# A change to a kernel

A Trainium2 kernel in raw Bass. Each change is traced through the code before it is run; then its result is given, and at the end why.

## The inputs

From the reference program:

~~~python
D_MODEL = 2048
BATCH = 1
SEQ = 256
DEPTH = 1
DEC_BATCH = 8
DEC_SEQ = 8
PAST_LEN = 2048
PAGE_SIZE = 128
NORM_EPS = 1e-6
RWKV_HEAD_DIM = 64
RWKV_WIDTH = D_MODEL // 2
RWKV_HEADS = RWKV_WIDTH // RWKV_HEAD_DIM
W_LORA = 96
A_LORA = 96
G_LORA = 256
RWKV_PROJ = 3 * RWKV_WIDTH + W_LORA + A_LORA + G_LORA
RWKV_GN_EPS = 64e-5
V_DIM = 128
MLA_WIDTH = D_MODEL - RWKV_WIDTH
MLA_HEADS = MLA_WIDTH // V_DIM
Q_LORA = 512
KV_LORA = 256
NOPE_DIM = 128
ROPE_DIM = 64
ROPE_THETA = 10000.0
MLA_SCALE = (NOPE_DIM + ROPE_DIM) ** -0.5
Q_BLOCK = 128
IN_PROJ = RWKV_PROJ + Q_LORA + KV_LORA + ROPE_DIM
MIX_WIDTH = RWKV_WIDTH + MLA_WIDTH
MEM_TOKENS = 256
MEM_HEADS = 4
MEM_HEAD_DIM = 128
MEM_WIDTH = MEM_HEADS * MEM_HEAD_DIM
MEM_SCALE = MEM_HEAD_DIM ** -0.5
N_GROUPS = 4
EXPERTS_PER_GROUP = 8
N_EXPERTS = N_GROUPS * EXPERTS_PER_GROUP
TOP_K = 2
EXPERT_FF = 512
MOE_BLOCK = 128
kernel_name = "hymba_rwkv7_mla_hmoe_step"
F32 = jnp.float32
~~~

The reference program's inputs, by name, type and shape:

~~~text
x_prompt: float32 [1, 256, 2048]
x_sample: float32 [8, 8, 2048]
mem_prompt: float32 [1, 256, 2048]
cache_kv_latent: float32 [1, 160, 128, 256]
cache_k_rope: float32 [1, 160, 128, 64]
cache_mem_k: float32 [1, 8, 256, 4, 128]
cache_mem_v: float32 [1, 8, 256, 4, 128]
state_rwkv: float32 [1, 8, 16, 64, 64]
state_rwkv_shift: float32 [1, 8, 3520]
page_table: int32 [8, 16]
ln_mix_g: float32 [1, 2048]
w_in: float32 [1, 2048, 4352]
rwkv_mu: float32 [1, 3520]
rwkv_w0: float32 [1, 1024]
rwkv_w_w2: float32 [1, 96, 1024]
rwkv_a0: float32 [1, 1024]
rwkv_w_a2: float32 [1, 96, 1024]
rwkv_w_g2: float32 [1, 256, 1024]
rwkv_k_k: float32 [1, 1024]
rwkv_k_a: float32 [1, 1024]
rwkv_r_k: float32 [1, 16, 64]
rwkv_gn_g: float32 [1, 1024]
rwkv_gn_b: float32 [1, 1024]
mla_q_norm_g: float32 [1, 512]
mla_w_qb: float32 [1, 512, 1536]
mla_kv_norm_g: float32 [1, 256]
mla_w_kvb: float32 [1, 256, 2048]
w_out: float32 [1, 2048, 2048]
ln_mem_g: float32 [1, 2048]
mem_norm_g: float32 [1, 2048]
w_mq: float32 [1, 2048, 512]
w_mk: float32 [1, 2048, 512]
w_mv: float32 [1, 2048, 512]
w_mo: float32 [1, 512, 2048]
ln_moe_g: float32 [1, 2048]
w_router_c: float32 [1, 2048, 4]
b_router_c: float32 [1, 4]
w_router_f: float32 [1, 2048, 32]
b_router_f: float32 [1, 32]
w_gate: float32 [1, 32, 2048, 512]
w_up: float32 [1, 32, 2048, 512]
w_down: float32 [1, 32, 512, 2048]
final_norm_g: float32 [2048]
~~~

## The kernel

This version passes the check below. Parts that the changes do not touch are left out, as marked.

~~~python
import math
from contextlib import ExitStack
import concourse.bass as bass
import numpy as np
from concourse import mybir
F32 = mybir.dt.float32
I32 = mybir.dt.int32
ALU = mybir.AluOpType
ACT = mybir.ActivationFunctionType
AX = mybir.AxisListType
D = 2048
DT = D // 128
SEQ, NB, ND = 256, 8, 8
TILE = (128, 128, NB * ND)
T = sum(TILE)
# ... lines 16 to 31 left out
CH = 32
SUB = 16
NCH = SEQ // CH
HP = 8
# ... lines 36 to 56 left out
        at, n = TABLE_AT[name]
# ... lines 58 to 107 left out
        at, n = VECTOR_AT[name]
        return self.vectors[:, at:at + n]
    def table(self, name):
        at, n = TABLE_AT[name]
        return self.tables_sb[:, at:at + n]
def load_front(nc, d, S):
    with ExitStack() as ctx:
# ... lines 115 to 120 left out
        cleared = sem("cleared"); rows_in = sem("vec_in"); x_in = [sem(f"x_in{i}") for i in range(3)]; prev_in = sem("prev_in"); tables_in = sem("tables_in"); ident_in = sem("ident_in")
# ... lines 122 to 127 left out
        at = [128 * i for i in range(3)]
        hT, xT = S.mix, S.xT
        squares = [S.xh[:, :, :].rearrange("p t n -> p (t n)")[:, D * e:D * e + D] for e in (0, 1, 0)]
        with nc.Block() as block:
# ... lines 132 to 184 left out
            def _(act):
# ... lines 186 to 191 left out
                for name, n in VECTORS[1:]:
                    r = VECTOR_AT[name][0]
                    src = d['rwkv_r_k'][0].rearrange("h n -> (h n)") if name == 'r_k' else d[names[name]][0]
# ... lines 195 to 223 left out
            def _(dve):
                def scale(i):
# ... lines 226 to 254 left out
                src = p_v[:, 0:224].rearrange("p (t b) -> p t b", b=8)
# ... lines 256 to 266 left out
def project_in(nc, d, S, outs):
    total = len(IN_TILES)
    MIXED = [s for s, (t, _, _) in enumerate(IN_TILES) if t < 28]
    with ExitStack() as ctx:
# ... lines 271 to 279 left out
        PAIR = 3 * T + E_W
        part = lambda i, n: lora[:, 2 * PAIR + T * i:2 * PAIR + T * i + n]
        cum, einv, bb = ([lora[:, PAIR * e + T * i:PAIR * e + T * i + T] for e in range(2)] for i in range(3))
# ... lines 283 to 290 left out
        high, low, done = sem("high"), sem("low"), sem("done"); parked = sem("xT_parked"); lora_in = sem("lora_in")
# ... lines 292 to 295 left out
        dst = [S.r[:, t, :] for t in range(8)] + [S.k[:, t, :] for t in range(8)] + [S.v[:, t, :] for t in range(8)] + [xw[:, 1, :], xa[:, :], xw[:, 2, :], xw[:, 3, :]] \
# ... lines 297 to 302 left out
        with nc.Block() as block:
# ... lines 304 to 455 left out
            def _(dve):
# ... lines 457 to 467 left out
                def front(j):
# ... lines 469 to 473 left out
                    dve.tensor_tensor_scan(cum[e], S.table("carry"), S.lw[:, j, :], 0.0, ALU.mult, ALU.add).then_inc(cum_made, 1)
                    dve.wait_ge(kp_part, j + 1)
                    dve.tensor_tensor(S.kp[:, j, :], S.kp[:, j, :], S.k[:, j, :], ALU.mult).then_inc(kp_made, 1)
# ... lines 477 to 479 left out
                    dve.scalar_tensor_tensor(nrm, S.r[:, j, :], r_k[:, j:j + 1], S.kp[:, j, :], ALU.mult, ALU.mult).then_inc(nrm_made, 1)
# ... lines 481 to 506 left out
                for s, (t, c, m) in enumerate(IN_TILES):
# ... lines 508 to 518 left out
                    elif t % 2:
                        dve.wait_ge(done, s + 1)
                        dve.wait_ge(other, t - 28)
                        dve.tensor_copy(dst[t], bank[0:m, 0:T]).then_inc(other, 1)
# ... lines 523 to 525 left out
                        finish_front(starts[s - 3])
FULL = HP * T
CHAIN = [(1, 0), (2, 3), (4, 5), (6, 7)] + [(0, 0)] * 5
FIN_ROUND = 4
# ... lines 530 to 545 stand in the diff
        if c == FIN_ROUND:
            uses += [(("fin", 0), "A"), (("fin", 1), "A")]
        if c >= FIN_ROUND and c < HP:
            uses.append((("cen", c - FIN_ROUND), "VA"))
# ... lines 550 to 570 left out
def rwkv_heads(nc, d, S, outs, sb):
    with ExitStack() as ctx:
# ... lines 573 to 576 left out
        at = {n: sum(w for _, w in names[:i]) for i, (n, _) in enumerate(names)}
        S.arena = sb("rw_arena", [128, sum(w for _, w in names)])
        S.at_X, S.at_solve = at["X"], at["solve"]
        eall = S.eall
        def flat(n, off, w):
            return S.arena[:, at[n] + off:at[n] + off + w]
# ... lines 583 to 585 left out
        rho, be, ka, al, bend = r, a, S.kp, S.al, lw
        pairs = lambda x: x.rearrange("p (m h n) -> p m h n", h=2, n=64)
        Ak = pairs(flat("epos", 0, 2048)); lower = flat("st_in", 0, 2048).rearrange("p (u z s) -> p u z s", z=2, s=CH); D_ = flat("tmp", 1536, 1024).rearrange("p (s u) -> p s u", s=CH)
        AkS = flat("epos", 2048, 256).rearrange("p (j n) -> p j n", j=HP)
        alflat = S.al.rearrange("p t n -> p (t n)"); aflat = S.a.rearrange("p t n -> p (t n)"); vflat = S.v.rearrange("p t n -> p (t n)"); lwflat = S.lw.rearrange("p t n -> p (t n)"); kpflat = S.kp[:, :, :].rearrange("p j t -> p (j t)")
        TN = alflat[:, 0:2048].rearrange("p (u z c) -> p u z c", z=4, c=SUB); TNS = alflat[:, 2048:2304].rearrange("p (j n) -> p j n", j=HP)
        W = {"be": flat("X", 0, 4096), "ke": S.arena[:, at["bb"]:at["bb"] + 4096]}
        WS = {"be": flat("X", 4096, 768).rearrange("p (j n) -> p j n", j=HP), "ke": kpflat[:, 0:768].rearrange("p (j n) -> p j n", j=HP)}
        units = {f: x.rearrange("p (m h n) -> p m h n", h=2, n=128) for f, x in W.items()}
        sides = {f: x.rearrange("p (m h z t) -> p m h z t", h=2, z=4, t=CH)[:, :, :, 0:4:3, :] for f, x in W.items()}
# ... lines 596 to 598 left out
        b_exp = vflat[:, 0:HP * 288].rearrange("p (j b n) -> p j b n", j=HP, b=4); k_exp = lwflat[:, 0:HP * 288].rearrange("p (j b n) -> p j b n", j=HP, b=4)
        Dl = flat("solve", 0, 3168).rearrange("p (b x) -> p b x", b=6)[:, :, 0:16 * CH].rearrange("p b (t s) -> p b t s", s=CH); tri = flat("solve", 0, CH * CH).rearrange("p (t s) -> p s t", t=CH)
        Tm = flat("solve", 3168, 1536).rearrange("p (b c s) -> p b c s", b=6, c=SUB); prod = flat("extra", 0, 512)
        DSm = flat("tmp", 2560, 256).rearrange("p (j s b) -> p j s b", j=HP, s=8); DSc = flat("tmp", 2816, 256).rearrange("p (s m) -> p s m", s=8)
# ... lines 603 to 614 stand in the diff
        st_out = [S.st_out, flat("einv", 0, 512)]
        bank = [ctx.enter_context(nc.psum_tensor(f"hb{i}", [128, 512], F32)) for i in range(8)]
        USES = head_uses()
        AT = {n: i for i, (n, _) in enumerate(USES)}
        count = lambda e, i: sum(e in x for _, x in USES[:i + 1])
        B = lambda n: bank[AT[n] % 8]
        filled = sem("rw_filled"); emptied = {"V": sem("rw_emptied_v"), "A": sem("rw_emptied_a")}
        names = ["bend_made", "kend_made", "cleared", "DS_summed", "laid", "multiplied", "solved", "turned_back", "lower_made", "tns_made", "spread_made", "Rk_masked", "exp_made", "R_exp_made", "mt_eye", "mts_eye", "g2_in", "biased", "g_maxed", "g_inverted", "scaled", "fin_out"]
        (bend_made, kend_made, cleared, DS_summed, laid, multiplied, solved, turned_back, lower_made, tns_made, spread_made, Rk_masked, exp_made, R_exp_made, mt_eye, mts_eye, g2_in, biased, g_maxed, g_inverted, scaled, fin_out) = (sem("rw_" + n) for n in names)
# ... lines 624 to 629 left out
        cut = lambda x, p: x.rearrange("p (j t) -> p j t", j=2 if p < 4 else HP)
# ... lines 631 to 635 left out
        def front_ends(eng, q):
            e = eall[:, 4 * q:4 * q + 4, :, :]
            for dst, src, made in ((bend, be, bend_made), (kend, ka, kend_made)):
                eng.tensor_tensor(pv(dst, q), pv(src, q), e[:, :, 0, :].unsqueeze(3).to_broadcast([128, 4, NCH, CH]), ALU.mult)
                eng.tensor_tensor(sv(dst, q), sv(src, q), e[:, :, 1, :].unsqueeze(3).to_broadcast([128, 4, NB, ND]), ALU.mult).then_inc(made, 1)
        full_of = lambda eng, n: eng.wait_ge(filled, AT[n] + 1)
        empty_of = lambda eng, e, n: eng.wait_ge(emptied[e], count(e, AT[n]))
        with nc.Block() as block:
            @block.sync
            def _(sp):
                def load(p):
                    for jj in range(2):
                        for h in range(2):
                            sp.dma_start(st_in[p][64 * jj:64 * jj + 64, :, 64 * h:64 * h + 64], state[:, 4 * p + 2 * jj + h, :, :].rearrange("b v k -> v b k")).then_inc(st_loaded[p], 16)
                full_of(sp, ("off", 1))
                load(0)
# ... lines 652 to 657 stand in the diff
                for j in range(HP):
                    sp.wait_ge(emptied["A"], count("A", AT[("st", j, 1)]))
                    for h in range(2):
                        sp.dma_start(state_out[:, 2 * j + h, :, :].rearrange("b v k -> v b k"), st_out[j % 2][64 * h:64 * h + 64, :].rearrange("v (b k) -> v b k", b=NB)).then_inc(st_stored[j % 2], 16)
# ... lines 662 to 667 left out
            def _(pool):
                pool.memset(DSc, 0.0).then_inc(cleared, 1)
                pool.memset(flat("solve", 3168, 1440), 0.0).then_inc(cleared, 1)
                pool.wait_ge(cleared, 2)
# ... lines 672 to 682 stand in the diff
                        empty_of(pool, "A", ("Rk", q, h))
# ... lines 684 to 697 stand in the diff
                    js = slice(4 * u, 4 * u + 4)
                    pool.tensor_tensor(mts[:, js, :, 0:64], eye.to_broadcast([128, 4, NB, 64]), eall[:, js, 1, :].unsqueeze(3).to_broadcast([128, 4, NB, 64]), ALU.mult).then_inc(mts_eye, 1)
# ... lines 700 to 707 stand in the diff
                empty_of(pool, "V", ("KS", 1))
                sample_R("ke", k_exp)
            @block.tensor
            def _(pe):
                def both(m, q, lhs, rhs):
                    for h in range(2):
                        free(pe, (m, q, h))
                    for jj in range(4):
                        j = 4 * q + jj
                        for i in range(2):
                            for x, h in ((0, 0), (1, 1), (1, 0), (0, 1)):
                                hk, t = slice(64 * h, 64 * h + 64), slice(128 * i + 64 * x, 128 * i + 64 * x + 64)
                                ins = pe.matmul(B((m, q, h))[64 * x:64 * x + 64, 128 * jj + 64 * i:128 * jj + 64 * i + 64], lhs[hk, j, t], rhs[hk, j, t], start=True, stop=True)
                                if jj == 3 and i == 1 and (x, h) in ((1, 0), (0, 1)):
                                    ins.then_inc(filled, 1)
                def sample(n, lhs, rhs):
                    free(pe, n)
                    for j in range(HP):
                        for x in range(2):
                            for h in range(2):
                                hk, t = slice(64 * h, 64 * h + 64), slice(SEQ + 32 * x, SEQ + 32 * x + 32)
                                ins = pe.matmul(B(n)[64 * h + 32 * x:64 * h + 32 * x + 32, 32 * j:32 * j + 32], lhs[hk, j, t], rhs[hk, j, t], start=True, stop=True)
                    ins.then_inc(filled, 1)
                def turn(f, n, x):
# ... lines 732 to 734 left out
                            ins = pe.transpose(B((f, n))[:, 128 * m:128 * m + 128], x[:, 2 * n + m // 2, 128 * (m % 2):128 * (m % 2) + 128], ident)
                    else:
                        for j in range(HP):
                            for h in range(2):
                                hk = slice(64 * h, 64 * h + 64)
                                ins = pe.matmul(B((f, n))[hk, 64 * j:64 * j + 64], x[hk, j, SEQ:T], ident[hk, hk], start=True, stop=True)
# ... lines 741 to 754 stand in the diff
                        pe.wait_ge(bend_made, 2)
                    if n[0] in pair and n[1] == "S":
                        sample(n, *pair[n[0]])
                    elif n[0] in pair and n[2] == 0:
                        both(n[0], n[1], *pair[n[0]])
# ... lines 760 to 766 stand in the diff
                        for h in range(2):
                            for x in range(2):
                                xx, o = slice(64 * x, 64 * x + 64), 16 * (2 * (m - 8 * u) + h)
                                ins = pe.matmul(B(("off", u))[xx, o:o + 16], lower[xx, 2 * m + h, :, :].rearrange("p z s -> p (z s)"), Bt[xx, 2 * m + h, :], start=True, stop=True)
                    ins.then_inc(filled, 1)
# ... lines 772 to 775 left out
                for u in range(2):
# ... lines 777 to 783 left out
                    ins.then_inc(filled, 1)
                Zs = units["be"]
                def by_pairs(n, j, lhs):
                    free(pe, (n, j))
                    for i in range(2):
                        for h in range(2):
                            for x in range(2):
                                xx, o = slice(64 * x, 64 * x + 64), 128 * (2 * i + h)
                                ins = pe.matmul(B((n, j))[xx, o:o + 128], lhs(xx, 2 * j + i, h), Zs[xx, 2 * j + i, h, :], start=True, stop=True)
                    ins.then_inc(filled, 1)
                def by_samples(n, u, lhs):
                    free(pe, (n, u))
                    for jj in range(4):
                        for g in range(4):
                            gg = slice(32 * g, 32 * g + 32)
                            ins = pe.matmul(B((n, u))[gg, 96 * jj:96 * jj + 96], lhs[gg, 4 * u + jj, :], WS["be"][gg, 4 * u + jj, :], start=True, stop=True)
                    ins.then_inc(filled, 1)
# ... lines 801 to 803 left out
                for j in range(HP):
                    empty_of(pe, "V", ("join", j // 4))
                    by_pairs("Z", j, lambda p, m, h: TN[p, 2 * m + h, :, :].rearrange("p z c -> p (z c)"))
# ... lines 807 to 820 stand in the diff
                        for jj in range(4):
                            m = 2 * (4 * q + jj) + i
                            for h in range(2):
                                for g in range(4):
                                    gg, lo = slice(32 * g, 32 * g + 32), 32 * (g % 2)
# ... lines 826 to 831 stand in the diff
                        free(pe, ("N", q, g))
                    for jj in range(4):
                        for i in range(2):
                            m = 2 * (4 * q + jj) + i
                            o = 128 * jj + 64 * i
                            for h in range(2):
                                for g in range(4):
                                    gg = slice(32 * g, 32 * g + 32)
                                    ins = pe.matmul(B(("N", q, g))[64 * h:64 * h + 64, o:o + 64], units["ke"][gg, m, h, 32:96], rows["v"][gg, m, 64 * h:64 * h + 64], start=True, stop=True)
                                    if (jj, i, h) == (3, 1, 1):
                                        ins.then_inc(filled, 1)
                for q in range(2):
                    for x in range(2):
                        free(pe, ("Yl", q, x))
                    for jj in range(4):
                        for i in range(2):
                            m = 2 * (4 * q + jj) + i
                            o = 128 * jj + 64 * i
                            for x, h in ((1, 1), (0, 0), (0, 1), (1, 0)):
                                hk, xx = slice(64 * h, 64 * h + 64), slice(64 * x, 64 * x + 64)
                                ins = pe.matmul(B(("Yl", q, x))[hk, o:o + 64].rearrange("p (z t) -> p z t", z=2), rows["v"][xx, m, 64 * h:64 * h + 64], sides["ke"][xx, m, h, :, :], start=True, stop=True)
                                if (jj, i) == (3, 1) and x != h:
                                    ins.then_inc(filled, 1)
                def maps(j):
# ... lines 856 to 860 left out
                    ins.then_inc(filled, 1)
                    for n in range(2):
                        free(pe, ("mts", j, n))
                    for n in range(2):
# ... lines 865 to 867 left out
                        ins.then_inc(filled, 1)
                def states(j):
# ... lines 870 to 872 left out
                    if j == 0:
                        pe.wait_ge(exp_made, 8)
                        pe.wait_ge(R_exp_made, 2)
                    for n in range(2):
                        for h in range(2):
                            gg, hk = slice(64 * h + 32 * n, 64 * h + 32 * n + 32), slice(64 * h, 64 * h + 64)
                            pe.matmul(B(("st", j, n))[hk, 0:288], rowsS["v"][gg, j, :], k_exp[gg, j, :, :].rearrange("p b n -> p (b n)"), start=True, stop=False)
                    for n in range(2):
                        empty_of(pe, "V", ("mts", j, n))
                        for b in range(4):
                            for h in range(2):
                                hk = slice(64 * h, 64 * h + 64)
                                ins = pe.matmul(B(("st", j, n))[hk, 72 * b:72 * b + 72], sig0[j % 2][hk, 64 * (4 * n + b):64 * (4 * n + b) + 64], mts[hk, j, 4 * n + b, :], start=False, stop=(b == 3))
                        ins.then_inc(filled, 1)
                pe.wait_ge(exp_made, 4)
                pe.wait_ge(R_exp_made, 1)
                def chain(c):
                    free(pe, ("ch", c))
                    empty_of(pe, "V", ("ch", c - 1) if c >= 2 else ("MR", 1, 1, 3))
                    if c == 1:
                        empty_of(pe, "A", ("N", 1, 3))
# ... lines 894 to 900 stand in the diff
                    if c == 1:
                        empty_of(pe, "A", ("Yl", 1, 1))
                    for j in range(HP):
                        for h in range(2):
                            hk = slice(64 * h, 64 * h + 64)
                            ins = pe.matmul(B(("yp", c))[hk, CH * j:CH * j + CH], S.nn[hk, c - 1, j, :], rho[hk, j, CH * c:CH * c + CH], start=True, stop=True)
                    ins.then_inc(filled, 1)
                sg = S.sg
                gate_w = lambda t, j: w_g2[:, t, 128 * j:128 * j + 128]
                def gates(j):
# ... lines 911 to 914 left out
                    ins.then_inc(filled, 1)
                def finals():
                    empty_of(pe, "V", ("ch", NCH - 1))
                    for u in range(2):
# ... lines 919 to 921 left out
                        ins.then_inc(filled, 1)
                def centre(p):
# ... lines 924 to 928 left out
                    pe.matmul(B(("cen", p))[:, :], S.table("centre"), piece(y, p), start=True, stop=True).then_inc(filled, 1)
                def spread(p):
# ... lines 931 to 934 left out
                    ins.then_inc(filled, 1)
                def inverses(p):
# ... lines 937 to 941 left out
                    ins.then_inc(filled, 1)
# ... lines 943 to 973 left out
            def _(act):
                done = lambda ins: ins.then_inc(emptied["A"], 1)
                def plain(n):
# ... lines 977 to 983 stand in the diff
                        done(act.copy(tok[n[0]][:, 512 * n[1]:512 * n[1] + 512], src))
                    elif n[1] < 4:
                        done(act.copy(units[n[0]][:, 4 * n[1]:4 * n[1] + 4, :, 32:96], src.rearrange("p (m h n) -> p m h n", h=2, n=64)))
                    else:
                        done(act.copy(WS[n[0]][:, :, 0:64], src.rearrange("p (j n) -> p j n", n=64)))
# ... lines 989 to 995 stand in the diff
                for z in range(4):
                    act.activation(TN[:, :, z, :], Nt, ACT.Copy, scale=quarter[:, z:z + 1]).then_inc(spread_made, 1)
                for n in range(5):
                    plain(("ke", n))
# ... lines 1000 to 1021 left out
                def state(j):
                    if j >= 2:
                        act.wait_ge(st_stored[j % 2], 32 * (j // 2))
                    for n in range(2):
                        full_of(act, ("st", j, n))
                        src = B(("st", j, n))[:, 0:288].rearrange("p (b n) -> p b n", b=4)
# ... lines 1028 to 1035 left out
                act.wait_ge(cleared, 5)
                for c in range(HP + 1):
# ... lines 1038 to 1051 left out
                    if c == 1:
                        act.wait_ge(exp_made, 8)
                        act.wait_ge(R_exp_made, 2)
# ... lines 1055 to 1061 left out
                roots(4)
            @block.vector
            def _(dve):
                done = lambda ins: ins.then_inc(emptied["V"], 1)
# ... lines 1066 to 1093 stand in the diff
                    k_[0] += 1
                    dve.tensor_tensor(tmp, known, coefficients, ALU.mult).then_inc(multiplied, 1)
                    dve.wait_ge(multiplied, k_[0])
                    return dve.tensor_reduce(dst, tmp, AX.X, ALU.add)
                for t in range(1, SUB):
                    n, w = (6, 8) if t < 8 else (2, SUB)
                    part = prod[:, 0:n * w * w].rearrange("p (b c s) -> p b c s", b=n, c=w)[:, :, 0:t, 0:t]
                    solve(t, Tm[:, 0:n, 0:t, t], Dl[:, 0:n, t, 0:t].unsqueeze(2).to_broadcast([128, n, t, t]), Tm[:, 0:n, 0:t, 0:t], part).then_inc(solved, 1)
                    if t >= 2 and pending:
                        evict(pending.pop(0))
                    dve.wait_ge(solved, t)
                for n in pending:
# ... lines 1106 to 1112 stand in the diff
                spread_off(0)
                dve.transpose(Ts, Tm[:, 2:6, 0:8, 0:8].rearrange("p b c t -> p c b t")).then_inc(turned_back, 1)
                spread_off(1)
                dve.wait_ge(turned_back, 3)
                dve.tensor_tensor(TNS.rearrange("p j (b t) -> p j b t", b=4), Ts[:, :, 0:HP].rearrange("p c j -> p j c").unsqueeze(2).to_broadcast([128, HP, 4, 8]),
                                  S.table("own4").unsqueeze(1).unsqueeze(3).to_broadcast([128, HP, 4, 8]), ALU.mult).then_inc(tns_made, 1)
# ... lines 1119 to 1123 left out
                        ins = dve.scalar_tensor_tensor(o, B(("join", u))[:, 0:256].rearrange("p (u c) -> p u c", c=SUB), quarter[:, z + 1:z + 2], o, ALU.mult, ALU.add)
                    done(ins)
                for j in range(1, HP, 2):
                    full_of(dve, ("Z", j))
# ... lines 1128 to 1133 stand in the diff
                    full_of(dve, ("K", j))
                    o = W["ke"][:, 512 * j:512 * j + 512]
                    done(dve.tensor_tensor(o, o, B(("K", j))[:, :], ALU.add))
                for u in range(2):
# ... lines 1138 to 1154 stand in the diff
                    done(dve.tensor_tensor(o, o, B(("ch", c))[:, :], ALU.add))
                def output(c):
                    full_of(dve, ("yp", c))
                    o = y[:, :, CH * c:CH * c + CH]
# ... lines 1159 to 1165 left out
                def normalise(p):
# ... lines 1167 to 1171 left out
                    js = (2 * p, 2 * p + 1) if p < 4 else range(HP)
# ... lines 1173 to 1177 left out
                    dve.wait_ge(scaled, 2 * p + len(js))
# ... lines 1179 to 1205 left out
def mla_project(nc, d, S, outs):
    with ExitStack() as ctx:
# ... lines 1208 to 1230 left out
        at = {output: k for k, output in enumerate(outputs)}
        with nc.Block() as block:
            @block.sync
            def _(sp):
# ... lines 1235 to 1239 left out
                for i, n in enumerate(TILE):
                    sp.wait_ge(tok_copied, 2 * (i + 1))
                    for o, src in ((0, S.c_tok), (1, S.kp_tok)):
                        dst = outs[2 + o][0, 0, 128 * i:128 * i + 128, :] if i < 2 else outs[8 + o][0].rearrange("b t n -> (b t) n")
# ... lines 1244 to 1401 left out
def mla_prompt(nc, d, S):
    with ExitStack() as ctx:
# ... lines 1404 to 1412 left out
        with nc.Block() as block:
# ... lines 1414 to 1460 left out
            def _(dve):
# ... lines 1462 to 1466 left out
                def largest(g):
                    i, w = GROUPS[g][0], 128 * (GROUPS[g][0] + 1)
                    dve.wait_ge(scored, g + 1)
                    src = p_s[g % 2][:, :].rearrange("p (x n) -> p x n", x=4)
# ... lines 1471 to 1520 left out
    S.pages = sb("page_numbers", [1, NB * NPG], I32)
    S.lat = [sb(f"lat{i}", [128, NPG, KVL]) for i in range(NBUF)]; S.rope = [sb(f"rope{i}", [128, NPG, ROPE]) for i in range(NBUF)]
    S.table_in = S.semaphore(nc, "page_table_in"); S.sp_in = [S.semaphore(nc, f"pages_in_sp{i}") for i in range(NBUF)]; S.pool_in = [S.semaphore(nc, f"pages_in_pool{i}") for i in range(NBUF)]
# ... lines 1524 to 1527 left out
        for cache, dst, which in loads:
# ... lines 1529 to 2047 left out
        S.wmo_in = [sem(f"wmo_in{i}") for i in range(4)]
# ... lines 2049 to 2204 left out
    before = sum(n for _, _, n in S.still_parts[g][:k])
    at, first, n = S.still_parts[g][k]
    sp.dma_start(at[:, FF * first:FF * first + FF * n], w_granule(d, 4 + g % 2, STILLS[g // 2])[:, FF * before:FF * before + FF * n]).then_inc(S.still_in[g], 16)
def still_tile(S, g, t):
    for at, first, n in S.still_parts[g]:
# ... lines 2210 to 2212 left out
def memory_out_and_route(nc, d, S):
    T = S.T
    with ExitStack() as ctx:
# ... lines 2216 to 2219 left out
        w_router, bias, xT, ident = S.w_router, S.router_bias, S.xT, S.ident
# ... lines 2221 to 2235 left out
        before = S.tables_sb[:, TABLE_W - 128:TABLE_W]
# ... lines 2237 to 2246 left out
        with nc.Block() as block:
# ... lines 2248 to 2353 left out
            def _(dve):
# ... lines 2355 to 2369 left out
                uses = {6: 0, 7: 1, 8: 2, 10: 3, 11: 4, 12: 5, 14: 6, 15: 7}
# ... lines 2371 to 2442 left out
def experts(nc, d, S, ident):
    with ExitStack() as ctx:
# ... lines 2445 to 2462 left out
        halves = S.x2_dram.rearrange("t (h n) -> (t h) n", h=2)
# ... lines 2464 to 2698 left out
def combine(nc, d, S, outs):
    with ExitStack() as ctx:
# ... lines 2701 to 2705 left out
        with nc.Block() as block:
            @block.sync
            def _(sp):
                for i, n in enumerate(TILE):
# ... lines 2710 to 2712 left out
                    dst = outs[0][0, 128 * i:128 * i + 128, :] if i < 2 else outs[1].rearrange("b t n -> (b t) n")
                    sp.dma_start(dst, y[i][0:n, :]).then_inc(stored, 16)
                sp.wait_ge(stored, 48)
            @block.scalar
            def _(act):
                act.activation(ss[:, 0, 3:4], S.eps[:, :], ACT.Sqrt).then_inc(squared, 1)
                for i, n in enumerate(TILE):
# ... lines 2720 to 2723 left out
                    act.activation(ss[0:n, i, 1:2], ss[0:n, i, 0:1], ACT.Sqrt, bias=S.eps[0:n, :], scale=1.0 / D).then_inc(root, 1)
# ... lines 2725 to 2727 left out
                act.activation(y[2][0:n, D // 2:], gained[0:n, :], ACT.Copy, scale=ss[0:n, 2, 2:3]).then_inc(ready[1], 1)
# ... lines 2729 to 2740 left out
def build(nc, d, outs):
    with ExitStack() as ctx:
        sb = lambda n, s, t=F32: ctx.enter_context(nc.sbuf_tensor(n, s, t))
        sem = lambda n: ctx.enter_context(nc.semaphore(n))
        S = Shared()
        S.T = T
        S.x2_dram = nc.dram_tensor("x2_dram", [T, D], F32).ap()
        S.xT_dram = nc.dram_tensor("xT_dram", [128, DT * T], F32).ap()
        S.tables_sb = sb("tables_sb", [128, TABLE_W]); S.vectors = sb("vectors", [128, 256]); S.eps = sb("eps", [128, 1])
        S.ident = S.table("ident")
        S.slot_of = sb("slot_of", [128, 2 * SL]); S.no_row = sb("no_row", [128, 1]); S.row_base = sb("row_base", [128, 1]); S.row_of = sb("row_of", [128, 3, NE, 4])
        S.pos_of = sb("pos_of", [128, 3, NE + 1]); S.most = sb("most", [128, 1], I32); S.shift = sb("shift", [128, 1])
        S.shifted = sem("shifted"); S.w_in = [sem(f"w_in_e{g}") for g in range(6)]
        low = sb("low", [128, 3 * D]); S.low_row = low
        at = [0]
# ... lines 2756 to 2761 left out
        S.qa, S.kv, S.kr, S.k, S.sg, S.st_out = part(128, 4, T), part(128, 2, T), part(64, T), part(128, 8, T), part(128, 2, T), part(128, 512)
        at[0] = 0
        S.mem_kT, S.mem_v, S.mem_q = part(128, MEMH, MEM), part(128, 2, 512), part(128, MEMH, T)
        S.mem_o = S.tables_sb[:, TABLE_AT["centre"][0]:TABLE_AT["centre"][0] + MEMH * T].rearrange("p (h n) -> p h n", h=MEMH)
        S.o_lat = low[:, 0:2 * MH * T].rearrange("p (c h n) -> p c h n", c=2, h=MH)
        S.probT_s = low[:, 2 * MH * T:2 * MH * T + 1024].rearrange("p (j n) -> p j n", j=8)
        S.h3 = low[:, :].rearrange("p (i t q) -> p i t q", i=3, t=DT)
        with ExitStack() as c1:
            sb1 = lambda n, s, t=F32: c1.enter_context(nc.sbuf_tensor(n, s, t))
            mix = sb1("mix", [128, DT, T])
# ... lines 2772 to 2779 stand in the diff
                    S.prev = sb3("mix_prev", [128, 28, NB]); S.raw_in = [S.semaphore(nc, f"raw_in{i}") for i in range(RAWS)]
                    load_front(nc, d, S)
                    project_in(nc, d, S, outs)
                with ExitStack() as c3:
# ... lines 2784 to 2790 left out
            with ExitStack() as c2:
                sb2 = lambda n, s, t=F32: c2.enter_context(nc.sbuf_tensor(n, s, t))
# ... lines 2793 to 2827 left out
def kernel(**inputs):
# ... lines 2829 to 2836 left out
    outs = [nc.dram_tensor(f"out_{i}_dram", shape, F32, kind="ExternalOutput").ap() for i, shape in enumerate(OUTPUTS)]
# ... lines 2838 to 2840 left out
~~~

## The check

Each version is built for the chip and then run in the instruction-level simulator with its race detector on. The run must end, and the outputs must be finite and agree with the reference within bounds. A version can fail by a data race, a semaphore race, a deadlock, NaN or inf, wrong values, a read of memory that it has not written, or a refusal by the build. The simulator fills memory that was never written with NaN and refuses most reads of bytes that still belong to an earlier tile.

## Change 1, to the kernel above

~~~diff
--- before.py
+++ after.py
@@ -530,16 +530,16 @@
 GATES = [(), (0,), (1,), (2,), (3,), (4,), (5, 6), (7,), ()]
 def head_uses():
     uses = []
-    uses += [(("DS",), "V"), (("D", 0), "A"), (("D", 1), "A")]
+    uses += [(("D", h, 0), "AV") for h in range(2)] + [(("DS",), "V")] + [(("D", h, 1), "AV") for h in range(2)]
     both = lambda m, q, e: [((m, q, h), e) for h in range(2)]
     turns = lambda f, *ns: [((f, n), "A") for n in ns]
     uses += both("Rb", 0, "V") + turns("v", 0, 1) + both("Rb", 1, "V") + turns("v", 2, 3) + [(("Rb", "S"), "V")] + turns("v", 4) + turns("al", 0)
-    uses += both("Ak", 0, "V") + turns("al", 1, 2) + both("Ak", 1, "V") + turns("al", 3, 4) + [(("Ak", "S"), "V")]
+    uses += turns("al", *range(1, 5))
     uses += both("Rk", 0, "A") + turns("be", 0, 1) + both("Rk", 1, "A") + turns("be", 2, 3) + [(("Rk", "S"), "V")] + turns("be", 4)
     uses += [(("off", u), "V") for u in range(2)] + turns("ke", *range(5)) + [(("join", u), "V") for u in range(2)]
     uses += [(("Z", j), "AV"[j % 2]) for j in range(HP)] + [(("ZS", u), "AV"[u]) for u in range(2)]
-    uses += [(("K", j), "V") for j in range(HP)] + [(("KS", u), "V") for u in range(2)]
-    uses += [(("MR", q, i, g), "V") for q in range(2) for i in range(2) for g in range(4)]
+    maps_and_responses = lambda q: [(("MR", q, i, g), "V") for i in range(2) for g in range(4)]
+    uses += maps_and_responses(0) + [(("K", j), "V") for j in range(HP)] + [(("KS", u), "V") for u in range(2)] + maps_and_responses(1)
     uses += [(("N", q, g), "A") for q in range(2) for g in range(4)] + [(("Yl", q, x), "A") for q in range(2) for x in range(2)]
     for c in range(HP + 1):
         first, second = CHAIN[c]
@@ -603,12 +603,12 @@
         Bt = flat("solve", 0, 512).rearrange("p (u t) -> p u t", t=SUB); Nt = flat("solve", 512, 512).rearrange("p (u c) -> p u c", c=SUB); Ts = flat("solve", 1024, 256).rearrange("p (c l) -> p c l", c=8)
         off = flat("tmp", 1536, 2048).rearrange("p (u z t) -> p u z t", z=4, t=SUB); quarter = S.table("quarter")
         mts = flat("solve", 0, HP * 576).rearrange("p (j b n) -> p j b n", j=HP, b=NB)
-        S.mt = S.arena[:, at["cum"]:at["cum"] + 4096].rearrange("p (j c n) -> p j c n", j=HP, c=NCH)
+        mt = [x.rearrange("p (j c n) -> p j c n", j=4, c=NCH) for x in (flat("cum", 0, 2048), flat("tmp", 1536, 2048))]
         S.nn = flat("X", 0, 4096).rearrange("p (c j n) -> p c j n", c=NCH, j=HP)
         assert at["epos"] == at["cum"] + FULL and HP * 336 >= 2560 and at["tmp"] == at["bb"] + FULL and FULL + 1536 == 4096
         S.y = y = S.al
-        sig0 = [flat("tmp", 2560 + 512 * i, 512) for i in range(2)];
-        st_in = [x.rearrange("p (b n) -> p b n", b=NB) for x in (flat("st_in", 0, 1024), flat("st_in", 1024, 1024), S.arena[:, at["cum"] + 4096:at["cum"] + 5120], flat("tmp", 1536, 1024))]
+        sig0 = [flat("epos", 512 * i, 512) for i in range(2)];
+        st_in = [x.rearrange("p (b n) -> p b n", b=NB) for x in (flat("st_in", 0, 1024), flat("st_in", 1024, 1024), S.arena[:, at["cum"] + 4096:at["cum"] + 5120], flat("X", 4096, 1024))]
         w_g2 = flat("bb", 0, 2048).rearrange("p (t n) -> p t n", t=2); fin = flat("tmp", 0, 1024)[0:64, :]
         gate = S.kp; sqg = aflat; cen = [flat("X", 512 * i, 512) for i in range(5)]; inv_g = [flat("tmp", 1280 + 16 * i, 16)[0:64, :] for i in range(5)]
         gn_eps = sb("gn_eps", [64, 1])
@@ -652,6 +652,8 @@
                 load(1)
                 full_of(sp, ("KS", 1))
                 load(2)
+                sp.wait_ge(exp_made, 4)
+                sp.wait_ge(R_exp_made, 1)
                 load(3)
                 full_of(sp, ("Yl", 1, 1))
                 sp.dma_start(w_g2, d['rwkv_w_g2'][0].rearrange("(t p) n -> p t n", p=128)).then_inc(g2_in, 16)
@@ -672,11 +674,10 @@
                 pool.memset(Tm.rearrange("p b c s -> p b (c s)")[:, 0:2, 0:SUB * SUB:SUB + 1], 1.0).then_inc(cleared, 1)
                 pool.memset(Tm.rearrange("p b c s -> p b (c s)")[:, 2:6, 0:8 * SUB:SUB + 1], 1.0).then_inc(cleared, 1)
                 pool.memset(gn_eps[:, :], GN_EPS).then_inc(cleared, 1)
+                pool.memset(lower[:, :, :, SUB:CH], 0.0).then_inc(cleared, 1)
                 front_ends(pool, 1)
-                empty_of(pool, "A", ("D", 1))
-                pool.tensor_tensor(lower, D_.rearrange("p s u -> p u s").unsqueeze(2).to_broadcast([128, 32, 2, CH]), S.table("lower64").rearrange("p (z s) -> p z s", z=2).unsqueeze(1).to_broadcast([128, 32, 2, CH]), ALU.mult).then_inc(lower_made, 1)
                 pool.wait_ge(laid, 2)
-                pool.wait_ge(lower_made, 1)
+                pool.wait_ge(lower_made, 2)
                 pool.memset(off, 0.0).then_inc(cleared, 1)
                 for q in range(2):
                     for h in range(2):
@@ -684,14 +685,14 @@
                         x = sides["ke"][:, 8 * q:8 * q + 8, h, :, :]
                         pool.tensor_tensor(x, x, S.table("upto64").rearrange("p (z t) -> p z t", z=2).unsqueeze(1).to_broadcast([128, 8, 2, CH]), ALU.mult).then_inc(Rk_masked, 1)
                 eye = S.table("eye2").unsqueeze(1).unsqueeze(1)
-                def chunk_eyes(js):
-                    n = js.stop - js.start
-                    pool.tensor_tensor(S.mt[:, js, :, :], eye.to_broadcast([128, n, NCH, 64]), eall[:, js, 0, :].unsqueeze(3).to_broadcast([128, n, NCH, 64]), ALU.mult).then_inc(mt_eye, 1)
+                def chunk_eyes(q):
+                    pool.tensor_tensor(mt[q], eye.to_broadcast([128, 4, NCH, 64]), eall[:, 4 * q:4 * q + 4, 0, :].unsqueeze(3).to_broadcast([128, 4, NCH, 64]), ALU.mult).then_inc(mt_eye, 1)
                 def sample_R(f, x_exp):
                     pool.tensor_copy(x_exp[:, :, :, 64:72], WS[f][:, :, 64:96].rearrange("p j (b t) -> p j b t", b=4)).then_inc(R_exp_made, 1)
                 full_of(pool, ("ke", 4))
-                chunk_eyes(slice(0, 5))
+                chunk_eyes(0)
                 full_of(pool, ("join", 1))
+                chunk_eyes(1)
                 pool.wait_ge(spread_made, 4)
                 pool.wait_ge(tns_made, 1)
                 for u in range(2):
@@ -700,8 +701,6 @@
                 empty_of(pool, "A", ("ZS", 0))
                 empty_of(pool, "V", ("ZS", 1))
                 sample_R("be", b_exp)
-                full_of(pool, ("KS", 1))
-                chunk_eyes(slice(5, 8))
                 for u in range(2):
                     js = slice(4 * u, 4 * u + 4)
                     pool.tensor_copy(mts[:, js, :, 64:72], rho[:, js, SEQ:T].rearrange("p j (b t) -> p j b t", b=NB)).then_inc(mts_eye, 1)
@@ -741,14 +740,20 @@
                     ins.then_inc(filled, 1)
                 for m in range(16):
                     if m == 8:
-                        sample(("DS",), al, be)
+                        for j in range(HP):
+                            for x in range(2):
+                                for h in range(2):
+                                    hk, t = slice(64 * h, 64 * h + 64), slice(SEQ + 32 * x, SEQ + 32 * x + 32)
+                                    ins = pe.matmul(B(("DS",))[64 * h + 32 * x:64 * h + 32 * x + 32, 64 * j:64 * j + 64].rearrange("p (f s) -> p f s", f=2), al[hk, j, t], S.rate_key[hk, :, j, t], start=True, stop=True)
+                        ins.then_inc(filled, 1)
                     for g in range(4):
                         for h in range(2):
                             hk, t = slice(64 * h, 64 * h + 64), slice(128 * (m % 2) + 32 * g, 128 * (m % 2) + 32 * g + 32)
-                            ins = pe.matmul(B(("D", h))[32 * g:32 * g + 32, 32 * m:32 * m + 32], al[hk, m // 2, t], be[hk, m // 2, t], start=True, stop=True)
-                            if (m, g) == (15, 3):
+                            o = 64 * (m % 8)
+                            ins = pe.matmul(B(("D", h, m // 8))[32 * g:32 * g + 32, o:o + 64].rearrange("p (f s) -> p f s", f=2), al[hk, m // 2, t], S.rate_key[hk, :, m // 2, t], start=True, stop=True)
+                            if (m % 8, g) == (7, 3):
                                 ins.then_inc(filled, 1)
-                pair = {"Rk": (ka, rho), "Rb": (be, rho), "Ak": (al, ka)}
+                pair = {"Rk": (ka, rho), "Rb": (be, rho)}
                 feature = {"v": v, "al": al, "be": bend, "ke": kend}
                 for n, _ in USES[AT[("Rb", 0, 0)]:AT[("off", 0)]]:
                     if n == ("al", 0):
@@ -760,7 +765,7 @@
                     elif n[0] in feature:
                         turn(n[0], n[1], feature[n[0]])
                 pe.wait_ge(turned_back, 1)
-                pe.wait_ge(lower_made, 1)
+                pe.wait_ge(lower_made, 2)
                 for u in range(2):
                     free(pe, ("off", u))
                     for m in range(8 * u, 8 * u + 8):
@@ -807,14 +812,7 @@
                 pe.wait_ge(tns_made, 1)
                 for u in range(2):
                     by_samples("ZS", u, TNS)
-                empty_of(pe, "V", ("Ak", "S"))
-                for j in range(HP):
-                    empty_of(pe, "AV"[j % 2], ("Z", j))
-                    by_pairs("K", j, lambda p, m, h: Ak[p, m, h, :])
-                for u in range(2):
-                    empty_of(pe, "AV"[u], ("ZS", u))
-                    by_samples("KS", u, AkS)
-                for q in range(2):
+                def maps_and_responses(q):
                     for i in range(2):
                         for g in range(4):
                             free(pe, ("MR", q, i, g))
@@ -826,6 +824,17 @@
                                     ins = pe.matmul(B(("MR", q, i, g))[64 * h:64 * h + 64, 96 * jj:96 * jj + 96], rows["al"][gg, m, 64 * h:64 * h + 64], Zs[gg, m, h, lo:lo + 96], start=True, stop=True)
                                     if (jj, h) == (3, 1):
                                         ins.then_inc(filled, 1)
+                for j in range(HP):
+                    empty_of(pe, "AV"[j % 2], ("Z", j))
+                maps_and_responses(0)
+                for h in range(2):
+                    empty_of(pe, "V", ("D", h, 1))
+                for j in range(HP):
+                    by_pairs("K", j, lambda p, m, h: Ak[p, m, h, :])
+                for u in range(2):
+                    empty_of(pe, "AV"[u], ("ZS", u))
+                    by_samples("KS", u, AkS)
+                maps_and_responses(1)
                 for q in range(2):
                     empty_of(pe, "V", ("K", 4 * q + 3))
                     for g in range(4):
@@ -894,7 +903,7 @@
                     for j in range(HP):
                         for h in range(2):
                             hk = slice(64 * h, 64 * h + 64)
-                            ins = pe.matmul(B(("ch", c))[hk, 64 * j:64 * j + 64], S.mt[hk, j, c, :], S.nn[hk, c - 1, j, :], start=True, stop=True)
+                            ins = pe.matmul(B(("ch", c))[hk, 64 * j:64 * j + 64], mt[j // 4][hk, j % 4, c, :], S.nn[hk, c - 1, j, :], start=True, stop=True)
                     ins.then_inc(filled, 1)
                 def outputs(c):
                     free(pe, ("yp", c))
@@ -977,7 +986,7 @@
                     src = B(n)[:, :]
                     full_of(act, n)
                     if n[0] == "D":
-                        done(act.copy(D_[:, :, n[1]:32:2], src.rearrange("p (m s) -> p s m", s=CH)))
+                        done(act.copy(D_[:, :, 16 * n[2] + n[1]:16 * n[2] + 16:2], src.rearrange("p (m f s) -> p f s m", f=2, s=CH)[:, 0, :, :]))
                     elif n[0] == "Rk":
                         done(act.copy(sides["ke"][:, 8 * n[1]:8 * n[1] + 8, n[2], :, :], src.rearrange("p (m z t) -> p m z t", z=2, t=CH)))
                     elif n[0] in tok:
@@ -989,7 +998,14 @@
                 def expand(x_exp, f):
                     for b in range(4):
                         act.activation(x_exp[:, :, b, 0:64], WS[f][:, :, 0:64], ACT.Copy, scale=S.table("own4")[:, b:b + 1]).then_inc(exp_made, 1)
-                for n, e in USES[:AT[("off", 0)]]:
+                for n, e in USES[:AT[("Rb", 0, 0)]]:
+                    if "A" in e:
+                        plain(n)
+                act.wait_ge(cleared, 6)
+                empty_of(act, "A", ("D", 1, 1))
+                for z in range(2):
+                    act.activation(lower[:, :, z, 0:SUB], D_[:, 0:SUB, :].rearrange("p s u -> p u s"), ACT.Copy, scale=quarter[:, 2 * z + 1:2 * z + 2]).then_inc(lower_made, 1)
+                for n, e in USES[AT[("Rb", 0, 0)]:AT[("off", 0)]]:
                     if e == "A":
                         plain(n)
                 act.wait_ge(turned_back, 2)
@@ -1066,28 +1082,29 @@
                 front_ends(dve, 0)
                 dve.wait_ge(cleared, 5)
                 full_of(dve, ("DS",))
-                done(dve.tensor_tensor(DSm, B(("DS",))[:, 0:256].rearrange("p (j b s) -> p j s b", j=HP, b=4), S.table("own4").unsqueeze(1).unsqueeze(1).to_broadcast([128, HP, 8, 4]), ALU.mult))
+                inS = B(("DS",))[:, :].rearrange("p (j f b s) -> p f j s b", j=HP, f=2, b=4)
+                dve.tensor_tensor(AkS.rearrange("p j (b s) -> p j s b", b=4), inS[:, 1], S.table("after8").rearrange("p (b s) -> p s b", b=4).unsqueeze(1).to_broadcast([128, HP, 8, 4]), ALU.mult)
+                done(dve.tensor_tensor(DSm, inS[:, 0], S.table("own4").unsqueeze(1).unsqueeze(1).to_broadcast([128, HP, 8, 4]), ALU.mult))
                 empty_of(dve, "V", ("DS",))
                 dve.tensor_reduce(DSc[:, :, 0:HP].rearrange("p s j -> p j s"), DSm, AX.X, ALU.add).then_inc(DS_summed, 1)
                 dve.wait_ge(DS_summed, 1)
                 dve.transpose(Dl[:, 2:6, 0:8, 0:8].rearrange("p b t s -> p s b t"), DSc).then_inc(laid, 1)
-                empty_of(dve, "A", ("D", 1))
+                empty_of(dve, "A", ("D", 1, 1))
                 dve.transpose(tri, D_).then_inc(laid, 1)
                 def evict(n):
                     full_of(dve, n)
                     if n[1] == "S":
-                        m = S.table("after8" if n[0] == "Ak" else "upto8")
                         if n[0] == "Rk":
                             dve.wait_ge(kend_made, 2)
-                        dst = AkS if n[0] == "Ak" else WS["be" if n[0] == "Rb" else "ke"][:, :, 64:96]
-                        done(dve.tensor_tensor(dst, B(n)[:, 0:256].rearrange("p (j t) -> p j t", j=HP), m.unsqueeze(1).to_broadcast([128, HP, 32]), ALU.mult))
+                        done(dve.tensor_tensor(WS["be" if n[0] == "Rb" else "ke"][:, :, 64:96], B(n)[:, 0:256].rearrange("p (j t) -> p j t", j=HP), S.table("upto8").unsqueeze(1).to_broadcast([128, HP, 32]), ALU.mult))
                         return
-                    src, at_ = B(n)[:, :], slice(8 * n[1], 8 * n[1] + 8)
-                    if n[0] == "Ak":
-                        done(dve.tensor_tensor(Ak[:, at_, n[2], :], src.rearrange("p (m n) -> p m n", n=64), S.table("after64").unsqueeze(1).to_broadcast([128, 8, 64]), ALU.mult))
+                    src, halves = B(n)[:, :], lambda x: S.table(x).rearrange("p (z t) -> p z t", z=2).unsqueeze(1).to_broadcast([128, 8, 2, CH])
+                    if n[0] == "D":
+                        empty_of(dve, "A", n)
+                        done(dve.tensor_tensor(Ak[:, 8 * n[2]:8 * n[2] + 8, n[1], :].rearrange("p m (z s) -> p m z s", z=2), src.rearrange("p (m f s) -> p f m s", f=2, s=CH)[:, 1].unsqueeze(2).to_broadcast([128, 8, 2, CH]), halves("after64"), ALU.mult))
                     else:
-                        done(dve.tensor_tensor(sides["be"][:, at_, n[2], :, :], src.rearrange("p (m z t) -> p m z t", z=2, t=CH), S.table("upto64").rearrange("p (z t) -> p z t", z=2).unsqueeze(1).to_broadcast([128, 8, 2, CH]), ALU.mult))
-                pending = [n for n, e in USES[AT[("Rb", 0, 0)]:AT[("off", 0)]] if e == "V"]
+                        done(dve.tensor_tensor(sides["be"][:, 8 * n[1]:8 * n[1] + 8, n[2], :, :], src.rearrange("p (m z t) -> p m z t", z=2, t=CH), halves("upto64"), ALU.mult))
+                pending = [n for n, e in USES[:AT[("off", 0)]] if "V" in e and n not in (("DS",), ("Rk", "S"))]
                 k_ = [0]
                 dve.wait_ge(laid, 2)
                 def solve(t, dst, coefficients, known, tmp):
@@ -1106,7 +1123,8 @@
                     evict(n)
                 dve.transpose(Bt.rearrange("p u t -> p t u"), Tm[:, 0:2, :, :].rearrange("p b c t -> p t b c")).then_inc(turned_back, 1)
                 dve.transpose(Nt.rearrange("p u c -> p c u"), Tm[:, 0:2, :, :].rearrange("p b c t -> p c b t")).then_inc(turned_back, 1)
-                dve.wait_ge(cleared, 6)
+                evict(("Rk", "S"))
+                dve.wait_ge(cleared, 7)
                 def spread_off(u):
                     full_of(dve, ("off", u))
                     done(dve.tensor_tensor(off[:, 16 * u:16 * u + 16, 1:4:2, :], B(("off", u))[:, 0:256].rearrange("p (u t) -> p u t", t=SUB).unsqueeze(2).to_broadcast([128, 16, 2, SUB]), quarter[:, 0:4:2].unsqueeze(1).unsqueeze(3).to_broadcast([128, 16, 2, SUB]), ALU.mult))
@@ -1128,6 +1146,18 @@
                     done(dve.tensor_copy(W["be"][:, 512 * j:512 * j + 512], B(("Z", j))[:, :]))
                 full_of(dve, ("ZS", 1))
                 done(dve.tensor_copy(WS["be"][:, 4:8, :].rearrange("p j n -> p (j n)"), B(("ZS", 1))[:, 0:384]))
+                def add_maps(q):
+                    dve.wait_ge(mt_eye, q + 1)
+                    for i in range(2):
+                        for g in range(4):
+                            full_of(dve, ("MR", q, i, g))
+                            src, c = B(("MR", q, i, g))[:, 0:384].rearrange("p (j n) -> p j n", j=4), 4 * i + g
+                            to_M, to_R = (slice(32, 96), slice(0, 32)) if g % 2 == 0 else (slice(0, 64), slice(64, 96))
+                            o = mt[q][:, :, c, :]
+                            dve.tensor_tensor(o, o, src[:, :, to_M], ALU.add)
+                            o = r[:, 4 * q:4 * q + 4, CH * c:CH * c + CH]
+                            done(dve.tensor_tensor(o, o, src[:, :, to_R], ALU.add))
+                add_maps(0)
                 dve.wait_ge(Rk_masked, 4)
                 empty_of(dve, "A", ("ke", 4))
                 for j in range(HP):
@@ -1138,17 +1168,7 @@
                     full_of(dve, ("KS", u))
                     o = WS["ke"][:, 4 * u:4 * u + 4, :].rearrange("p j n -> p (j n)")
                     done(dve.tensor_tensor(o, o, B(("KS", u))[:, 0:384], ALU.add))
-                for q in range(2):
-                    dve.wait_ge(mt_eye, q + 1)
-                    for i in range(2):
-                        for g in range(4):
-                            full_of(dve, ("MR", q, i, g))
-                            src, c = B(("MR", q, i, g))[:, 0:384].rearrange("p (j n) -> p j n", j=4), 4 * i + g
-                            to_M, to_R = (slice(32, 96), slice(0, 32)) if g % 2 == 0 else (slice(0, 64), slice(64, 96))
-                            o = S.mt[:, 4 * q:4 * q + 4, c, :]
-                            dve.tensor_tensor(o, o, src[:, :, to_M], ALU.add)
-                            o = r[:, 4 * q:4 * q + 4, CH * c:CH * c + CH]
-                            done(dve.tensor_tensor(o, o, src[:, :, to_R], ALU.add))
+                add_maps(1)
                 def link(c):
                     full_of(dve, ("ch", c))
                     o = S.nn[:, c, :, :].rearrange("p j n -> p (j n)")
@@ -2772,8 +2792,8 @@
             S.mix, S.r, S.lw = mix, mix[:, 0:8, :], mix[:, 8:16, :]
             with ExitStack() as c2:
                 sb2 = lambda n, s, t=F32: c2.enter_context(nc.sbuf_tensor(n, s, t))
-                va = sb2("rw_va", [128, DT, T]); S.v, S.a = va[:, 0:8, :], va[:, 8:16, :]; S.xT = va
-                S.kp, S.al = sb2("rw_kp", [128, HP, T]), sb2("rw_al", [128, HP, T]); S.eall = sb2("e_all", [128, HP, 2, NCH])
+                vak = sb2("rw_vak", [128, 3 * HP, T]); S.v, S.a, S.kp = vak[:, 0:8, :], vak[:, 8:16, :], vak[:, 16:24, :]; S.xT = vak[:, 0:DT, :]; S.rate_key = vak[:, 8:24, :].rearrange("p (f j) t -> p f j t", f=2)
+                S.al = sb2("rw_al", [128, HP, T]); S.eall = sb2("e_all", [128, HP, 2, NCH])
                 with ExitStack() as c3:
                     sb3 = lambda n, s, t=F32: c3.enter_context(nc.sbuf_tensor(n, s, t))
                     S.xh, S.xl = sb3("x_high", [128, DT, T], FR), sb3("x_low", [128, DT, T], FR); S.raw = [sb3(f"w_in_raw{i}", [128, DT, 128]) for i in range(RAWS)]
~~~

### Trace

1. The diff in order.
- `head_uses`: `D` splits into four uses marked "AV" around `DS`; `Ak` uses go; `MR` splits around `K`/`KS`. This shifts nearly every later bank number and every emptied count.
- Buffers: `S.mt` becomes two blocks (`cum` 0..2047 and `tmp` 1536..3583); `sig0` moves to `epos` 0..1023; `st_in[3]` moves to `X` 4096..5119.
- SP: two waits stand before `load(3)`.
- Pool: an upper-half memset of `lower` replaces the product; `lower_made` goes from 1 to 2; `chunk_eyes` moves earlier.
- PE: `DS` and `D` use the moving operand `S.rate_key`; `Ak` matmuls go; `MR` 0 runs before `K`.
- ACT: `D_` copies take half a bank; two activations write `lower`.
- DVE: `AkS` comes from `DS`, `Ak` from `D`; the `pending` list changes; `RkS` is evicted late; `add_maps` splits.
- Allocation: `vak` holds v, a and kp together.

2. Use numbers. `[(("D", h, 0), "AV") for h in range(2)]` gives D00 = 0 and D10 = 1. DS = 2, D01 = 3, D11 = 4. Then Rb00 = 5, Rb01 = 6, v0 = 7, v1 = 8 (bank 0), Rb10 = 9 (bank 1), Rb11 = 10 (bank 2). MR 0 takes 49..56, K 57..64, KS 65 and 66, MR 1 67..74. The PE fills m = 0..7 of D, then DS at `m == 8`, then m = 8..15. D00 and D10 signal at `(m % 8, g) == (7, 3)` with m = 7, so `filled` rises as 1, 2, 3 (DS), 4, 5. The fill order matches the table.

3. Is the new matmul operand legal and written? `S.rate_key` is `vak[:, 8:24]` viewed as f = 2 by j = 8: f = 0 is a (`be`), f = 1 is kp (`ka`). The slice `[hk, :, j, t]` has 2 x 32 columns, and the output is 64 columns of one bank. For D, o runs 0, 64, .. 448, ending at column 511, inside one 2 KiB bank. DS uses 64 j to 64 j + 63, also ending at 511. The partition comes from dim 0 alone. The bytes are those of `S.a` and `S.kp` under an alias, written in the projection. This closes.

4. Are the ACT and DVE reads of a D bank apart? ACT copies with `full_of(act, n)` and `done`, raising the A count. In `evict`, D does `empty_of(dve, "A", n)` before its read: counts 1, 2, 3, 4 for the four D uses, with DS not counted. The Trainium skill's PSUM page says that two engines on one bank and quadrant collide even when both only read; this wait keeps them apart.

5. Does the V count hold? The two printed definitions are `count = lambda e, i: sum(e in x for _, x in USES[:i + 1])` and `empty_of = lambda eng, e, n: eng.wait_ge(emptied[e], count(e, AT[n]))`. For V the flags of uses 0..4 are 1, 1, 1, 1, 1, since `"V" in "AV"` is true. So count("V", AT[("DS",)]) = count("V", 2) = 3. In the old table DS was use 0 and the count was 1.

6. Walk the DVE from its start.
- `front_ends(dve, 0)` raises `bend_made` and `kend_made`, not `emptied["V"]`.
- `dve.wait_ge(cleared, 5)`: pool's five memsets DSc, solve, two Tm, gn_eps reach it, as its inner wait for 2 needs only its own first two.
- `full_of(dve, ("DS",))` waits `filled` >= 3, met after step 2's order.
- The `AkS` product carries no increment.
- `done(dve.tensor_tensor(DSm, ...))` raises `emptied["V"]` from 0 to 1.
- `empty_of(dve, "V", ("DS",))` waits `emptied["V"]` >= 3.

7. Can something else supply the two missing increments? `done` of the DVE is the only printed increment of `emptied["V"]`; ACT's `done` raises `emptied["A"]`, and pool and PE only wait. On the DVE, D00 and D10 are evicted from `pending`, whose first pop sits in the solve loop at t = 2, after this wait in the same stream. The hunk starts directly under the `done` definition, so no unseen line lies between the start of the block and the wait. The DVE stands at value 1 waiting for 3, and the increments are its own later instructions. No schedule frees it.

8. What do the others do meanwhile? ACT empties the four D banks and writes `lower`. The `free` lines are left out; uses 0..7 have first occupants, and v1 = 8 needs D00 emptied by V as well, so the PE is likely to stop too. Pool reaches `pool.wait_ge(laid, 2)`, and both `laid` increments come from DVE transposes after the stuck wait, so pool stops as well.

9. Could a race occur before that point? `DSm` is `tmp` 2560..2815, `DSc` 2816..3071, `D_` 1536..2559: disjoint. `AkS` is `epos` 2048..2303, past `Ak` at 0..2047. ACT's write of `lower[..., 0:16]` follows `act.wait_ge(cleared, 6)` and its own `empty_of(act, "A", ("D", 1, 1))`, value 4. Pool's memset covers columns 16..31 only. Nothing collides here.

10. Is the `off` memset safe? `off` is `tmp` 1536..3583, over `D_`, `DSm` and `DSc`. Pool waits `laid` 2 (both transposes, the second reading `D_`) and `lower_made` 2 (ACT's last reads of `D_`). The DVE waits `cleared` 7: five, then `lower`, then `off`. The numbers add up.

11. The later moves, briefly. `mt[1]` lies over `off`; `chunk_eyes(1)` follows `full_of(pool, ("join", 1))`, use 38, after the join matmuls that read `off`. `sig0` lies over `Ak`, whose reads end with K; the state loads are partly left out. `st_in[3]` lies over `WS["be"]`, and `load(3)` waits for `exp_made` 4 and `R_exp_made` 1; the `ZS`/`KS` matmuls read it too, and the ACT calls that raise `exp_made` are left out. None is reached.

12. Weighing. The riskiest data accesses of the early part are ordered. The one certain fault is the V count at DS: the table puts two V evictions in front of DS while the DVE evicts DS first. It is met near the start of the heads block on every schedule, so the forecast is a stopped run.

Verdict before the run: it deadlocks (chance of passing: 3 in 100).

### Result

The version deadlocked.

~~~text
DeadlockException: Deadlock detected!
simulate(): machine quiescent with 24 timeline(s) still parked — deadlock:
  core 0 I-3264: parked on SemWait { wait: SyncWait { sync_type: semaphore, id: 162, ant_name: Some("rw_filled"), wait_mode: sem_ge_imm, wait_value: Some(32), wait_reg: None }, receive_overhead_ns: 0 }
  core 0 I-3328: parked on SemWait { wait: SyncWait { sync_type: semaphore, id: 169, ant_name: Some("rw_laid"), wait_mode: sem_ge_imm, wait_value: Some(2), wait_reg: None }, receive_overhead_ns: 8 }
  core 0 I-3559: parked on SemWait { wait: SyncWait { sync_type: semaphore, id: 163, ant_name: Some("rw_emptied_v"), wait_mode: sem_ge_imm, wait_value: Some(2), wait_reg: None }, receive_overhead_ns: 12 }
  core 0 I-5391: parked on SemWait { wait: SyncWait { sync_type: semaphore, id: 162, ant_name: Some("rw_filled"), wait_mode: sem_ge_imm, wait_value: Some(12), wait_reg: None }, receive_overhead_ns: 8 }
[cut]
~~~

## Trying a fix

Steps 5 to 7 found the stop; its wait for 3 is likely cut from the message. The printed `rw_emptied_v` >= 2 is `free` for `Rb10`. `v1` needed only V >= 1, likely met by `DS`, so `D00` loses its bank unread. Table, fill and eviction orders must agree.

~~~diff
--- before.py
+++ after.py
@@ -531,5 +531,5 @@
 def head_uses():
     uses = []
-    uses += [(("D", h, 0), "AV") for h in range(2)] + [(("DS",), "V")] + [(("D", h, 1), "AV") for h in range(2)]
+    uses += [(("DS",), "V")] + [(("D", h, i), "AV") for i in range(2) for h in range(2)]
     both = lambda m, q, e: [((m, q, h), e) for h in range(2)]
     turns = lambda f, *ns: [((f, n), "A") for n in ns]
@@ -740,5 +740,5 @@
                     ins.then_inc(filled, 1)
                 for m in range(16):
-                    if m == 8:
+                    if m == 0:
                         for j in range(HP):
                             for x in range(2):
~~~

`DS` becomes use 0, is filled first and waits for V count 1, which its own eviction supplies. The four `D` uses then have V counts 2 to 5 in `pending` order, and A counts 1 to 4. `v1` reuses the bank of `DS`; `Rb10` waits for `D00`. Later use numbers stay. The first PE products need no new wait within this block. The main risk is a hidden fault in the moved buffers, whose accesses are partly left out. Chance of passing: 77 in 100.

The patched version passed the check.

The run confirms that the two hunks together clear the stop and pass the check; neither ran alone, and the patched version was not run on a chip. It cures the fault. It gives up only the place of `DS` between the two halves of `D`; the shared operand and the split uses stay. The cause reads `rw_emptied_v` >= 2 as `free` for `Rb10` outright, but the `free` lines are left out, so that is likely only. It also calls the bank of `D00` unread, which is too strong: ACT had emptied that use before it got past `("v", 1)`, and only the half that the DVE turns into `Ak` was unread.

## Why change 1 failed

The deciding rule comes from the code: `count` turns a use's place in the table into a semaphore value, so a counted wait stands for its use only if the engine has by then emptied exactly the uses up to it in the table. Before the change `DS` was use 0, the first V use and the DVE's first eviction, so its wait for 1 was met by its own product.

A chip would hang too: no other engine's printed code increments `emptied["V"]`, and the Trainium skill's page on debugging hangs lists unsatisfiable semaphore waits as a cause.

The trace in hindsight. The forecast of a deadlock was right. Steps 5 to 7 decided it: the count of 3, and the DVE's single increment before the wait.

Step 8 is partly false: "v1 = 8 needs D00 emptied by V as well, so the PE is likely to stop too". By the table that use needs V >= 1, which the `DS` eviction had already supplied, so the PE likely passed it and stopped at use 9, which needs 2. ACT's wait for use 11 agrees, as ACT had got past `("v", 1)`. The step rested on the left-out `free` lines.

The message confirms what step 8 says of pool. Step 11 left the reuse of `st_in[3]` partly open on unseen lines. This deadlock does not settle it; the patched version leaves those lines unchanged and passed.

To carry over. When a change reorders or adds entries in a use table whose index sets semaphore targets, list for each engine the order in which it actually empties the uses. Compare that with the table before trusting any counted wait.
